# A change to a kernel

A Trainium2 kernel in raw Bass. Each change is traced through the code before it is run; then its result is given, and at the end why.

## The inputs

From the reference program:

~~~python
D_MODEL = 2048
BATCH = 1
SEQ = 256
DEPTH = 1
CHUNK = 64
Q_BLOCK = 128
N_BRANCH = 3
D_RNN = D_MODEL // 2
N_RNN_BLOCKS = 8
RNN_BLOCK = D_RNN // N_RNN_BLOCKS
CONV_WIDTH = 4
LRU_C = 8.0
N_HEADS = 8
HEAD_DIM = 128
D_ATTN = N_HEADS * HEAD_DIM
D_POOL = D_MODEL // 2
POOL_WINDOWS = (2, 4, 8, 16)
N_POOL_GROUPS = 4
POOL_GROUP = D_POOL // N_POOL_GROUPS
D_FF = ((-(-8 * D_MODEL // 3) + 255) // 256) * 256
NORM_EPS = 1e-6
IN_SIZES = (D_RNN, D_RNN, D_ATTN, D_ATTN, D_ATTN, N_HEADS, D_POOL, N_BRANCH * D_MODEL)
D_IN = D_RNN * 2 + D_ATTN * 3 + N_HEADS + D_POOL + N_BRANCH * D_MODEL
GRID_W = 64
A_Q_HEADS = 8
A_KV_HEADS = 2
A_GROUP = A_Q_HEADS // A_KV_HEADS
B_HEADS = 8
WIN_ROWS_MAX = 8
WIN_COLS = 16
A_WIDTH = A_Q_HEADS * HEAD_DIM
B_WIDTH = B_HEADS * HEAD_DIM
MIX_WIDTH = A_WIDTH + B_WIDTH
A_KV_WIDTH = A_KV_HEADS * HEAD_DIM
IN_WIDTH = A_WIDTH + 2 * A_KV_WIDTH + 3 * B_WIDTH
D_FF_2 = 4 * D_MODEL
PLE_DIM = 256
ROPE_THETA = 10000.0
def setup_inputs(seed=0):
    out = dict(first_inputs(seed))
    for name, value in second_inputs(seed + 1).items():
        if name != "x":
            out[name + "_2"] = value
    return out
def setup_inputs(seed=0):
    import zlib
    import numpy as np
    out = dict(_drawn_inputs(seed))
    spreads = {}
    factors = {'b_rg': 8.0,
     'b_ig': 8.0,
     'q_norm_2': 4.469,
     'k_norm_2': 3.49,
     'pre_ple_norm_2': 5.735,
     'rel_pos_bias_2': 3.885}
    for name, (base, spread) in spreads.items():
        noise = np.random.default_rng([zlib.crc32(name.encode()), seed]).standard_normal(out[name].shape)
        drawn = base * np.exp(spread * noise) if base else spread * noise
        out[name] = __import__('jax').numpy.asarray(drawn.astype(out[name].dtype))
    for name, factor in factors.items():
        out[name] = (out[name] * factor).astype(out[name].dtype)
    return out
~~~

## The kernel

This version passes the check below. Parts that the changes do not touch are left out, as marked.

~~~python
import math
from contextlib import ExitStack
import concourse.bass as bass
from concourse import mybir
F32 = mybir.dt.float32
F32R = mybir.dt.float32r
ALU = mybir.AluOpType
ACT = mybir.ActivationFunctionType
AX = mybir.AxisListType
ds = bass.ds
P = 128
T = 256
# ... lines 13 to 17 left out
KF = D_FF // P
# ... lines 19 to 23 left out
GATES_AT = 10
# ... lines 25 to 73 left out
def build(nc, w, xT, pT, columns, w_gates, w_pool, rel_bias, near_mask, causal_mask, rope_cos,
          rope_sin, rope_turn, inv_count, unit, outT):
    ctx = ExitStack()
    with ctx:
# ... lines 78 to 131 left out
        wgate = a_rnn.put("wgate", [P, 2 * P])
# ... lines 133 to 242 left out
        def tile_matmuls(pe, stage, dp, dt, tile, first_block, chunks, rhs, norm=None, tile_sem=None, between=None,
# ... lines 244 to 247 left out
            for c in range(chunks):
# ... lines 249 to 251 left out
                if between and c in between:
                    between[c]()
# ... lines 254 to 281 left out
        def scalar_split(act, stage, dp, k, ahead=RING):
# ... lines 283 to 288 left out
        def vector_split(dve, stage, dp, k, ahead=RING):
# ... lines 290 to 365 left out
        def h_chunk(c):
# ... lines 367 to 373 left out
        rnn_p = S("gates", "rnn_tensor")
        rnn_g = S("y2 y3 iu gl a2 b_in", "rnn_gpsimd")
        wgate_landed = sem("wgate_landed")
# ... lines 377 to 381 left out
        gates_done = {s: sem(f"{s}_gate_sigmoid") for s in ("rnn", "attn", "pool")}
# ... lines 383 to 404 left out
        kv_p = S("stat turn v", "kv_tensor")
        b2_v = S("g rstd cos sin sum q maxA nmaxA recipA p0A p1A sB maxB nmaxB recipB p0B p1B lowA",
                 "heads_vector")
        b2_a = S("square root e0A e1A pAT e0B e1B highA", "heads_scalar")
        b2_p = S("stat turn scoresA scoresB pTA outA", "heads_tensor")
        tail_v = S("vtok low", "tail_vector")
        tail_a = S("pT high", "tail_scalar")
        tail_p = S("pT vT out", "tail_tensor")
        b2_g = S("rbm", "heads_gpsimd")
        rbias_landed = sem("rbias_landed")
        sq_v = S("sq low", "mlp_vector")
        sq_a = S("high", "mlp_scalar")
        acc_zero = sem("acc_zeroed")
        acc_added = sem("acc_added")
        p_split = sem("p_split")
        ple_a = sem("ple_sigmoid")
        ple_v = sem("ple_gated")
        stored = sem("stored")
        x_landed = [sem(f"x_landed{n}") for n in range(4)]
        x_mixed = sem("x_mixed")
        x_mlped = sem("x_mlped")
        x_final = sem("x_final")
        post_gained = sem("post_gained")
        result_t = sem("result_scaled")
        result_v = sem("result_by_vector")
        result_g = sem("result_by_gpsimd")
        p_landed = sem("p_landed")
        block = ctx.enter_context(nc.Block())
        @block.sync
        def _(sp):
            def load(n, group):
                sp.dma_start(raw[:, n % RING, :], w[group, n % RING]).then_inc(landed[n % RING], 16)
            def load_x(n):
                c = slice(4 * n, 4 * n + 4)
                sp.dma_start(x[:, c, :], xT[:, c, :]).then_inc(x_landed[n], 16)
            sp.dma_start(cols[:, :], columns).then_inc(columns_landed, 16)
            load(0, 0)
            load_x(0)
            load_x(1)
            load_x(2)
            load(1, 0)
            load_x(3)
            load(2, 0)
            load(3, 0)
            sp.dma_start(ident[:, :], unit).then_inc(unit_landed, 16)
            with nc.sync.Fori(1, PIECES // RING) as g:
                for r in range(RING):
                    sp.wait_ge(split_done, g * RING + (r + 1 - RING))
                    load(r, g)
            for r in range(PIECES % RING):
                n = PIECES // RING * RING + r
                sp.wait_ge(split_done, n + 1 - RING)
                load(r, PIECES // RING)
            for first in range(0, KD, 2):
                c = slice(first, first + 2)
                sp.wait_ge(result_v, min(first + 2, RESULT_V))
                if first + 2 > RESULT_V:
                    sp.wait_ge(result_g, 2 * (first + 2 - RESULT_V))
                sp.dma_start(outT[:, c, :], x[:, c, :]).then_inc(stored, 16)
            sp.wait_ge(stored, KD // 2 * 16)
        @block.gpsimd
        def _(pool):
            def mul(dst, a, b, after, done):
                for s_, v in after:
                    pool.wait_ge(s_, v)
                nc.gpsimd.tensor_tensor(dst, a, b, ALU.mult).then_inc(*done)
            def log_sigmoid(buf, x_, factor, dst, done):
                B = lambda k: buf[:, k, :]
                count = [0]
                def step(ins):
                    count[0] += 1
                    ins.then_inc(done, 1)
                    pool.wait_ge(done, count[0])
                step(nc.gpsimd.tensor_tensor(B(5), B(4), B(4), ALU.mult))
                step(nc.gpsimd.tensor_scalar(B(6), B(5), 1.0 / 19.0, None, ALU.mult))
                for odd in (17, 15, 13, 11, 9, 7, 5, 3):
                    step(nc.gpsimd.tensor_scalar(B(6), B(6), 1.0 / odd, None, ALU.add))
                    step(nc.gpsimd.tensor_tensor(B(6), B(6), B(5), ALU.mult))
                step(nc.gpsimd.tensor_scalar(B(6), B(6), 1.0, -2.0 * factor, ALU.add, ALU.mult))
                step(nc.gpsimd.tensor_tensor(B(6), B(6), B(4), ALU.mult))
                step(nc.gpsimd.tensor_scalar(B(1), x_, 0.0, factor, ALU.min, ALU.mult))
                step(nc.gpsimd.tensor_tensor(dst, B(6), B(1), ALU.add))
                assert count[0] == LOG_SIGMOID_STEPS
            pool.wait_ge(vector_chain, LS_STEPS)
            log_sigmoid(ls, cols[:, COL["lam"]:COL["lam"] + 8], 8.0, decay[:, :], decay_log)
            nc.gpsimd.memset(total[:, :], 0.0).then_inc(even_added, 1)
            for k in range(KD // 2):
                pool.wait_ge(norms["mix1"].squared, 2 * k + 1)
                pool.wait_ge(even_added, k + 1)
                nc.gpsimd.tensor_tensor(total[:, :], total[:, :], four_squares(2 * k), ALU.add)\
                    .then_inc(even_added, 1)
            with nc.gpsimd.Fori(0, 8) as i:
                pool.dma_start(wgate[:, :], w_gates[i]).then_inc(wgate_landed, 16)
                mul(y2[:, :], ry[:, :], ry[:, :], [(tile_scaled, scaled("rnn", i * 4, 1))], rnn_g.done("y2"))
                mul(y3[:, :], y2[:, :], ry[:, :], [(rnn_g.sem, rnn_g.at("y2", i))], rnn_g.done("y3"))
                mul(iu[:, :], i_g[:, :], u[:, :], [(rnn_a.sem, rnn_a.at("i", i))], rnn_g.done("iu"))
                mul(gl[:, :], ry[:, :], sg[:, :], [(rnn_a.sem, rnn_a.at("gelu_sig", i))], rnn_g.done("gl"))
                mul(a2[:, :], a_t[:, :], a_t[:, :], [(rnn_a.sem, rnn_a.at("a", i))], rnn_g.done("a2"))
                mul(b_in[:, :], sq[:, :], iu[:, :], [(rnn_a.sem, rnn_a.at("sqrt", i)), (rnn_g.sem, rnn_g.at("iu", i))],
                    rnn_g.done("b_in"))
            pool.wait_ge(vector_chain, F_STEPS - 2)
            log_sigmoid(lf, lf[:, 0, :], 1.0, lf[:, 7, :], forget_log)
            pool.wait_ge(rnn_v.sem, rnn_v.at("low", 7))
            pool.dma_start(cmask[:, :, :], causal_mask).then_inc(const2_landed, 16)
            pool.wait_ge(const2_landed, 16)
            with nc.gpsimd.Fori(0, 8) as i:
                pool.wait_ge(att_a.sem, att_a.at("bias1", i))
                nc.gpsimd.tensor_tensor(biasm[:, :, :], bias[:, :, :], cmask[:, :, :], ALU.add)\
                    .then_inc(*att_g.done("biasm"))
            pool.wait_ge(att_v.sem, att_v.at("low", 7))
            pool.dma_start(inv[:, :, :], inv_count).then_inc(const3_landed, 16)
            pool.dma_start(wpool[:, :, :, :], w_pool).then_inc(const3_landed, 16)
            pool_steps = [0]
            def step(ins):
                pool_steps[0] += 1
                ins.then_inc(pooled_done, 1)
                pool.wait_ge(pooled_done, pool_steps[0])
            step(nc.gpsimd.memset(sums[:, :, :, :], 0.0))
            pool.wait_ge(poolx_pad, 1)
            pool.wait_ge(const3_landed, 32)
            for g in range(4):
                src = pool_x[:, 2 * g:2 * g + 2, :]
                for level in range(g + 1):
                    lag = 1 << level
                    dst = sums[:, level % 2, :, :]
                    step(nc.gpsimd.tensor_tensor(dst[:, :, 16:PADT], src[:, :, 16:PADT],
                                                 src[:, :, 16 - lag:PADT - lag], ALU.add))
                    src = dst
                means = sums[:, (g + 1) % 2, :, 16:PADT]
                for m in range(2):
                    step(nc.gpsimd.tensor_tensor(means[:, m, :], src[:, m, 16:PADT], inv[:, g, :], ALU.mult))
                step(nc.gpsimd.tensor_tensor(pooled[:, 2 * g:2 * g + 2, :], means,
                                             pool_x[:, 2 * g:2 * g + 2, 16:PADT], ALU.subtract))
            for o in range(KD):
                pool.wait_ge(branch_mul["pool_branch"], o + 1)
                nc.gpsimd.tensor_tensor(merged[:, o, :], merged[:, o, :], tmp[:, o % 2, :], ALU.add)\
                    .then_inc(merged_added, 1)
            add_squares(pool, norms["ffn1"])
            pool.wait_ge(norms["ffn1"].sums, 1)
            a, b_ = norms["final"], norms["mix2"]
            nc.gpsimd.memset(total[:, :], 0.0).then_inc(a.added, 2)
            nc.gpsimd.memset(total_g[:, :], 0.0).then_inc(b_.added, 2)
            with nc.gpsimd.Fori(0, 8) as i:
                for b in range(2):
                    for n, buf, into in ((a, sq2, total), (b_, sqg2, total_g)):
                        pool.wait_ge(n.squared, i * 2 + (b + 1))
                        pool.wait_ge(n.added, i * 2 + (b + 2))
                        nc.gpsimd.tensor_tensor(into[:, :], into[:, :], buf[:, b, :], ALU.add).then_inc(n.added, 1)
            pool.wait_ge(down_x, 16)
            for dst, src in ((cos_t[:, :], rope_cos), (sin_t[:, :], rope_sin), (turn[:, :], rope_turn),
                             (nmask[:, :, :], near_mask)):
                pool.dma_start(dst, src).then_inc(const4_landed, 16)
            pool.wait_ge(const4_landed, 64)
            with nc.gpsimd.Fori(0, 8) as i:
                pool.wait_ge(rbias_landed, i * 16 + 16)
                nc.gpsimd.tensor_tensor(rbm[:, :, :], rbias[:, :, :], nmask[:, :, :], ALU.add)\
                    .then_inc(*b2_g.done("rbm"))
            pool.wait_ge(tail_v.sem, tail_v.at("low", 7))
            pool.dma_start(p_raw[:, :, :], pT).then_inc(p_landed, 16)
            def update(n, src):
                pool.wait_ge(n.rstd, 1)
                for c in range(KD):
                    nc.gpsimd.tensor_tensor(src[:, c, :], src[:, c, :], rstd_x[:, :], ALU.mult)\
                        .then_inc(post_scaled, 1)
            pool.wait_ge(norms["mix2"].sums, 1)
            add_squares(pool, norms["mixed2"])
            update(norms["mixed2"], mix32)
            pool.wait_ge(x_mixed, 16)
            nc.gpsimd.memset(acc[:, :, :], 0.0).then_inc(acc_zero, 1)
            add_squares(pool, norms["mlped2"])
            update(norms["mlped2"], acc)
            add_squares(pool, norms["pled2"])
            pool.wait_ge(norms["pled2"].rstd, 1)
            for k, c in enumerate(range(RESULT_V, KD)):
                nc.gpsimd.tensor_tensor(e[:, c, :], e[:, c, :], rstd_x[:, :], ALU.mult).then_inc(result_g, 1)
                pool.wait_ge(result_g, 2 * k + 1)
                nc.gpsimd.tensor_tensor(x[:, c, :], x[:, c, :], e[:, c, :], ALU.add).then_inc(result_g, 1)
        POOL_STEPS = 1 + sum(g + 1 + 3 for g in range(4))
        POOLED = [1 + sum(k + 1 + 3 for k in range(g + 1)) for g in range(4)]
        @block.scalar
        def _(act):
            def split(stage, dp, k):
                scalar_split(act, stage, dp, k)
            def act_op(dst, src, fn, after, done, **kw):
                for s_, v in after:
                    act.wait_ge(s_, v)
                return nc.scalar.activation(dst, src, fn, **kw).then_inc(*done)
            act_op(ls[:, 3, :], ls[:, 2, :], ACT.Exp, [(vector_chain, LS_STEPS - 3)], (scalar_chain, 1),
# ... lines 593 to 608 left out
            def recurrence(i, first):
                dp, dt = i * 8, i * 4
                split("rnn", dp, 0)
                scalar_low(act, "rnn", dp, 1, 0)
                split("rnn", dp, 1)
                if first:
                    act.wait_ge(vector_chain, 3)
                    norm_root(act, norms["mix1"])
                split("rnn", dp, 2)
                scalar_low(act, "rnn", dp, 3, 1)
                split("rnn", dp, 3)
                split("rnn", dp, 4)
                act_op(r_g[:, :], psS[:, 0, :], ACT.Sigmoid, [(rnn_p.sem, rnn_p.at("gates", i))],
                       rnn_a.done("r"), bias=col("b_rg", i))
                act_op(i_g[:, :], psS[:, 1, :], ACT.Sigmoid, [], rnn_a.done("i"), bias=col("b_ig", i))
                act_op(sg[:, :], inner[:, :], ACT.Sigmoid, [(rnn_v.sem, rnn_v.at("inner", i))],
                       rnn_a.done("gelu_sig"), scale=2.0 * math.sqrt(2.0 / math.pi))
                act_op(a_t[:, :], r_g[:, :], ACT.Exp, [(rnn_a.sem, rnn_a.at("r", i))], rnn_a.done("a"),
                       scale=decay[:, ds(i, 1)])
                act_op(th[:, :], r_g[:, :], ACT.Tanh, [], rnn_a.done("th"), scale=decay[:, ds(i, 1)])
                scalar_low(act, "rnn", dp, 5, 2)
                split("rnn", dp, 5)
                split("rnn", dp, 6)
                act_op(sq[:, :], gap[:, :], ACT.Sqrt, [(rnn_v.sem, rnn_v.at("gap", i))], rnn_a.done("sqrt"),
                       scale=-1.0)
                scalar_low(act, "rnn", dp, 7, 3)
                split("rnn", dp, 7)
                for b in range(2):
                    act_op(gate[:, i * 2 + b, :], tsum[:, b, :], ACT.Sigmoid,
                           [(tile_scaled, scaled("rnn", dt, 2 + b))], (gates_done["rnn"], 1))
                act_op(y[:, i, 0:T], y_r[:, :], ACT.Copy, [(rnn_v.sem, rnn_v.at("y", i))], rnn_a.done("high"))
            recurrence(0, True)
            with nc.scalar.Fori(1, 8) as i:
                recurrence(i, False)
# ... lines 643 to 902 left out
        def _(dve):
# ... lines 904 to 962 left out
            def recurrence(i, first):
                dp, dt = i * 8, i * 4
                V = lambda name: (rnn_v.sem, rnn_v.at(name, i))
                split("rnn", dp, 0)
                if first:
                    vsum("rnn", dt, 0, tsum[:, 0, :])
                    split("rnn", dp, 1)
                    norm_rstd(dve, norms["mix1"])
                    dve.wait_ge(norms["mix1"].rstd, 1)
                    vector_scale(dve, "rnn", dt, None, 0, rx[:, 3:3 + T], tsum[:, 0, :])
                else:
                    vscaled("rnn", dt, 0, tsum[:, 0, :], rx[:, 3:3 + T])
                    split("rnn", dp, 1)
                ts(u[:, :], rx[:, 0:T], col("conv0", i), col("conv_b", i), ALU.mult, ALU.add,
                   [(tile_scaled, scaled("rnn", dt, 0))], rnn_v.done("conv0"))
                for k, (before, name) in enumerate((("conv0", "conv1"), ("conv1", "conv2"), ("conv2", "u")), 1):
                    stt(u[:, :], rx[:, k:k + T], col(f"conv{k}", i), u[:, :], ALU.mult, ALU.add,
                        [V(before)], rnn_v.done(name))
                split("rnn", dp, 2)
                vscaled("rnn", dt, 1, tsum[:, 1, :], ry[:, :])
                split("rnn", dp, 3)
                split("rnn", dp, 4)
                stt(inner[:, :], y3[:, :], 0.044715, ry[:, :], ALU.mult, ALU.add,
                    [(rnn_g.sem, rnn_g.at("y3", i))], rnn_v.done("inner"))
                vscaled("rnn", dt, 2, tsum[:, 0, :])
                split("rnn", dp, 5)
                stt(gap[:, :], a2[:, :], 1.0, th[:, :], ALU.add, ALU.mult,
                    [(rnn_g.sem, rnn_g.at("a2", i)), (rnn_a.sem, rnn_a.at("th", i))], rnn_v.done("gap"))
                split("rnn", dp, 6)
                vscaled("rnn", dt, 3, tsum[:, 1, :])
                split("rnn", dp, 7)
                dve.wait_ge(rnn_g.sem, rnn_g.at("b_in", i))
                nc.vector.tensor_tensor_scan(hid[:, :], a_t[:, :], b_in[:, :], 0.0, ALU.mult, ALU.add)\
                    .then_inc(*rnn_v.done("hid"))
                tt(y_r[:, :], gl[:, :], hid[:, :], ALU.mult, [V("hid")], rnn_v.done("y"))
                tt(y[:, i, T:2 * T], y_r[:, :], y[:, i, 0:T].bitcast(F32), ALU.subtract,
                   [(rnn_a.sem, rnn_a.at("high", i))], rnn_v.done("low"))
            recurrence(0, True)
            with nc.vector.Fori(1, 8) as i:
                recurrence(i, False)
# ... lines 1003 to 1009 left out
            def branch(stage, gates):
                muls = branch_mul[stage]
                first = stage == "rnn_branch"
                dve.wait_ge(gates_done[gates], 16)
                def tiles(i):
                    for t in range(4):
# ... lines 1016 to 1019 left out
                        dst = merged[:, o, :] if first else tmp[:, t % 2, :]
# ... lines 1021 to 1028 left out
                        elif not first:
# ... lines 1030 to 1032 left out
                if first:
# ... lines 1034 to 1037 left out
                if first:
# ... lines 1039 to 1240 left out
            dve.wait_ge(acc_zero, 1)
            for j in range(2):
                if j == 1:
                    tt(p_hl[:, :, T:2 * T], p_raw[:, :, :], p_hl[:, :, 0:T].bitcast(F32), ALU.subtract,
                       [(p_split, 1)], (p_split, 1))
                with nc.vector.Fori(0, 16) as i:
                    dp, dt = j * 128 + i * 4, j * 48 + i * 2
                    for b in range(2):
                        m = j * 32 + i * 2 + b
                        split("mlp", dp, 2 * b)
                        vscaled("mlp", dt, b, tsum[:, b, :], None)
                        stt(tmp[:, b, :], tsum[:, b, :], 0.0, tsum[:, b, :], ALU.max, ALU.mult,
                            [(tile_scaled, scaled("mlp", j * 32 + i * 2, b))], sq_v.done("sq"))
                        split("mlp", dp, 2 * b + 1)
                        tt(hidden2[:, i * 2 + b, T:2 * T], tmp[:, b, :], hidden2[:, i * 2 + b, 0:T].bitcast(F32),
                           ALU.subtract, [(sq_a.sem, sq_a.at("high", m))], sq_v.done("low"))
                with nc.vector.Fori(0, 8) as i:
                    dp, dt = j * 128 + i * 8, j * 48 + i * 2
                    for k in range(8):
                        if k % 4 == 3:
                            b = k // 4
                            vsum("mlp", dt, 32 + b, tsum[:, b, :])
                            tt(acc[:, i * 2 + b, :], acc[:, i * 2 + b, :], tsum[:, b, :], ALU.add,
                               [(tile_summed, summed("mlp", dt, 32 + b))], (acc_added, 1))
                        split("mlp", dp, 64 + k)
            for t in range(16):
                vsum("ple", 0, t, e[:, t, :])
                if t == 5:
                    norm_rstd(dve, norms["mlped2"], rstd_x)
                if t % 4 == 3:
                    split("ple", 0, t // 4)
                if t >= KD - EARLY:
                    c = t - (KD - EARLY)
                    tt(x[:, c, :], x[:, c, :], acc[:, c, :], ALU.add, [(post_scaled, KD + c + 1)], (x_mlped, 1))
                    if c > 1:
                        h_low(dve, norms["ple2"], 0, c - 2, col("pre_ple", c - 2))
            updated(norms["ple2"], norms["mlped2"], acc, KD, "pre_ple", x_mlped)
            def embed(i, last):
                for b in range(2):
                    if not last:
                        split("ple_gate", i * 4, 2 * b)
                    vscaled("ple_gate", i * 2, b, tsum[:, b, :])
                    if not last:
                        split("ple_gate", i * 4, 2 * b + 1)
                    tt(e[:, i * 2 + b, :], e[:, i * 2 + b, :], tmp[:, b, :], ALU.mult,
                       [(ple_a, i * 2 + (b + 1))], (ple_v, 1))
            with nc.vector.Fori(0, 7) as i:
                embed(i, False)
            embed(7, True)
            norm_rstd(dve, norms["pled2"], rstd_x)
            dve.wait_ge(norms["pled2"].rstd, 1)
            def scale_e(c):
                tt(e[:, c, :], e[:, c, :], rstd_x[:, :], ALU.mult, [], (result_t, 1))
            scale_e(0)
            for c in range(RESULT_V):
                if c + 1 < RESULT_V:
                    scale_e(c + 1)
                tt(x[:, c, :], x[:, c, :], e[:, c, :], ALU.add, [(result_t, c + 1)], (result_v, 1))
        @block.tensor
        def _(pe):
            mm = nc.tensor.matmul
            def tile(stage, dp, dt, t, first_piece, rhs, chunks=KD, norm=None, between=None, ready=None):
                tile_matmuls(pe, stage, dp, dt, t, first_piece * BLOCKS, chunks, rhs, norm, between=between,
                             ready=ready)
            def transposed(dst, src):
                return nc.tensor.transpose(dst, src, ident[:, :])
            pe.wait_ge(vector_chain, 2)
            def recurrence(i, first):
                dp, dt = i * 8, i * 4
                def gates():
                    pe.wait_ge(wgate_landed, i * 16 + 16)
                    pe.wait_ge(rnn_v.sem, rnn_v.at("u", i))
                    mm(psS[:, 0, :], wgate[:, 0:P], u[:, :], start=True, stop=True)
                    mm(psS[:, 1, :], wgate[:, P:2 * P], u[:, :], start=True, stop=True)\
                        .then_inc(*rnn_p.done("gates"))
                tile("rnn", dp, dt, 0, 0, h_chunk, norm=norms["mix1"] if first else None)
                tile("rnn", dp, dt, 1, 2, h_chunk)
                if first:
                    pe.wait_ge(even_added, KD // 2 + 1)
                    mm(psN[:, 0:T], ones[:, :], total[:, :], start=True, stop=False)
                    pe.wait_ge(odd_added, KD // 2 + 1)
                    mm(psN[:, 0:T], ones[:, :], total_g[:, :], start=False, stop=True)\
                        .then_inc(norms["mix1"].sums, 1)
                tile("rnn", dp, dt, 2, 4, h_chunk, between={GATES_AT: gates})
                tile("rnn", dp, dt, 3, 6, h_chunk)
            recurrence(0, True)
            with nc.tensor.Fori(1, 8) as i:
                recurrence(i, False)
            tile("forget", 0, 0, 0, 0, h_chunk)
            def branch_tiles(stage, i, between=((), ())):
                for t in range(4):
                    tile(stage, i * 4, i * 4, t, t, y_chunk, chunks=8, between=between[1] if t == between[0] else None)
            def forget_transposed():
                pe.wait_ge(unit_landed, 16)
                pe.wait_ge(vector_chain, F_STEPS)
                for b in range(2):
                    last = transposed(psV[:, b * P:(b + 1) * P], fcum[:, b * P:(b + 1) * P])
                last.then_inc(*forget_p.done("FT"))
            def branch(stage, ready, before):
                pe.wait_ge(*before)
                branch_tiles(stage, 0, (0, {7: lambda: pe.wait_ge(*ready)}))
                with nc.tensor.Fori(1, 3) as i:
                    branch_tiles(stage, i)
                if stage == "rnn_branch":
                    branch_tiles(stage, 3, (2, {4: forget_transposed}))
                else:
                    branch_tiles(stage, 3)
            branch("rnn_branch", (rnn_v.sem, rnn_v.at("low", 7)), (rnn_v.sem, rnn_v.at("low", 6)))
            with nc.tensor.Fori(0, 8) as i:
                dp, dt = i * 12, i * 6
                for t in range(3):
                    tile("attn", dp, dt, t, 2 * t, h_chunk)
                pe.wait_ge(tile_scaled, scaled("attn", dt, 1))
                for b in range(2):
                    last = mm(psS[:, b, :], qT[:, b * P:(b + 1) * P], kT[:, :], start=True, stop=True)
                last.then_inc(*att_p.done("scores"))
                pe.wait_ge(att_v.sem, att_v.at("fsel", i))
                mm(psF[:, 0, :], ones[:, :], fsel[:, :], start=True, stop=True).then_inc(*att_p.done("fk"))
                tile("attn", dp, dt, 3, 6, h_chunk)
                pe.wait_ge(tile_scaled, scaled("attn", dt, 2))
                for b in range(2):
                    last = transposed(psV[:, b * P:(b + 1) * P], vT[:, b * P:(b + 1) * P])
                last.then_inc(*att_p.done("vT"))
                tile("attn", dp, dt, 4, 8, h_chunk)
                pe.wait_ge(att_v.sem, att_v.at("p1", i))
                for b in range(2):
                    for kb_ in range(2):
                        last = transposed(psT[:, kb_, b * P:(b + 1) * P], pr[:, b, kb_ * P:(kb_ + 1) * P])
                last.then_inc(*att_p.done("pT"))
                tile("attn", dp, dt, 5, 10, h_chunk)
                pe.wait_ge(att_a.sem, att_a.at("prT", i))
                pe.wait_ge(att_v.sem, att_v.at("vtok", i))
                for b in range(2):
                    last = mm(psO[:, 0:T], vtok[:, b, :], prT[:, b, :], start=b == 0, stop=b == 1)
                last.then_inc(*att_p.done("out"))
            branch("attn_branch", (att_v.sem, att_v.at("low", 7)), (att_v.sem, att_v.at("low", 6)))
            with nc.tensor.Fori(0, POOLED_AFTER) as i:
                for b in range(2):
                    tile("pool", i * 4, i * 2, b, 2 * b, h_chunk)
            pe.wait_ge(const3_landed, 32)
            for g in range(4):
                pe.wait_ge(pooled_done, POOLED[g])
                if g == 3:
                    pe.wait_ge(pool_a.sem, pool_a.at("s1"))
                bank = (psS, psF, psT)[g % 3]
                for m in range(2):
                    for c in range(2):
                        last = mm(bank[:, m, :], wpool[:, g, c, m * P:(m + 1) * P], pooled[:, 2 * g + c, :],
                                  start=c == 0, stop=c == 1)
                last.then_inc(*pool_p.done(f"y{g}"))
            with nc.tensor.Fori(POOLED_AFTER, 8) as i:
                for b in range(2):
                    tile("pool", i * 4, i * 2, b, 2 * b, h_chunk)
            branch("pool_branch", (pool_v.sem, pool_v.at("l7")), (pool_v.sem, pool_v.at("l6")))
            tile("out", 0, 0, 0, 0, merged_chunk, ready=merged_low)
            tile("out", 0, 0, 1, 2, merged_chunk)
            with nc.tensor.Fori(1, 8) as i:
                for b in range(2):
                    tile("out", i * 4, i * 2, b, 2 * b, merged_chunk)
            tile("up", 0, 0, 0, 0, h_chunk, norm=norms["ffn1"])
            norm_tensor(pe, norms["ffn1"])
            tile("up", 0, 0, 1, 2, h_chunk)
            with nc.tensor.Fori(1, KF) as i:
                for b in range(2):
                    tile("up", i * 4, i * 2, b, 2 * b, h_chunk)
            pe.wait_ge(up_v.sem, up_v.at("low", KF - 2))
            def last_hidden():
                pe.wait_ge(up_v.sem, up_v.at("low", KF - 1))
            with nc.tensor.Fori(0, 2) as i:
                for t in range(8):
                    tile_matmuls(pe, "down", i * KF, i * 8, t, t * KF, KF, lambda c: hidden[:, c, :],
                                 between=None if t else {KF - 1: last_hidden})
# ... lines 1413 to 1438 left out
            def heads(j, m, dp, dt, with_tail, first=None):
# ... lines 1440 to 1460 left out
                if with_tail:
                    probabilities, values, product = tail(m - 1, j)
                    tile("mix", dp, dt, 2, 4, h_chunk, between={7: probabilities, 11: values})
                    tile("mix", dp, dt, 3, 6, h_chunk, between={2: product, 10: stat_and_turn})
                else:
                    tile("mix", dp, dt, 2, 4, h_chunk, between=first)
                    tile("mix", dp, dt, 3, 6, h_chunk, between={10: stat_and_turn})
                tile("mix", dp, dt, 4, 8, h_chunk, between={12: scores_a})
                tile("mix", dp, dt, 5, 10, h_chunk, between={9: scores_b, 12: probabilities_a})
# ... lines 1470 to 1473 left out
            for j in range(2):
                if j == 0:
                    tile("mix", 0, 0, 0, 0, h_chunk, norm=norms["mix2"])
                    block1_norms()
                else:
                    tile("mix", j * 36, j * 18, 0, 0, h_chunk)
                tile("mix", j * 36, j * 18, 1, 2, h_chunk)
# ... lines 1481 to 1503 left out
            tile("wo", 0, 0, 0, 0, lambda c: mixed[:, c, :],
                 between={5: probabilities, 7: last_global, 10: values, 14: product, 15: last_mixed})
# ... lines 1506 to 1510 left out
            tile("mlp", 0, 0, 0, 0, h_chunk, norm=norms["mlp2"])
            tile("mlp", 0, 0, 1, 2, h_chunk)
            for j in range(2):
                with nc.tensor.Fori(1 - j, 16) as i:
                    for b in range(2):
                        tile("mlp", j * 128 + i * 4, j * 48 + i * 2, b, 2 * b, h_chunk)
# ... lines 1517 to 1519 left out
                with nc.tensor.Fori(0, 8) as i:
                    for b in range(2):
                        tile("mlp", j * 128 + i * 8, j * 48 + i * 2, 32 + b, 64 + 4 * b,
                             lambda c: hidden2[:, c, :], chunks=32, between=None if b else {31: last_hidden})
# ... lines 1524 to 1528 left out
            tile("ple_gate", 0, 0, 0, 0, h_chunk, norm=norms["ple2"])
            tile("ple_gate", 0, 0, 1, 2, h_chunk)
            with nc.tensor.Fori(1, 8) as i:
                for b in range(2):
                    tile("ple_gate", i * 4, i * 2, b, 2 * b, h_chunk)
# ... lines 1534 to 1619 left out
def _arrays(inputs):
# ... lines 1621 to 1641 left out
    return {
# ... lines 1643 to 1646 left out
        "w_gates": np.ascontiguousarray(np.concatenate([A["w_rg"][0], A["w_ig"][0]], axis=2)),
# ... lines 1648 to 1651 left out
_ORDER = ["w", "xT", "pT", "columns", "w_gates", "w_pool", "rel_bias", "near_mask", "causal_mask", "rope_cos",
# ... lines 1653 to 1667 left out
~~~

## The check

Each version is built for the chip and then run in the instruction-level simulator with its race detector on. The run must end, and the outputs must be finite and agree with the reference within bounds. A version can fail by a data race, a semaphore race, a deadlock, NaN or inf, wrong values, a read of memory that it has not written, or a refusal by the build. The simulator fills memory that was never written with NaN and refuses most reads of bytes that still belong to an earlier tile. The race detector takes semaphore waits and drains, with what follows from them, as order. Queue order serves between TensorE's matmuls and transposes, except in the row-tile case below; on another engine it does not order a compute instruction's write after an earlier compute instruction's read, whatever the distance. It also counts as data races, when nothing orders them, two engines on one PSUM bank and 32-partition quadrant, reads included; two matmuls from different row tiles of one tiling mode into one bank and quadrant; and two Pool instructions in which different Q7 cores both read or both write the same 16 partitions, the cores being counted from each operand's start partition. A wait on an engine's compute instruction covers its earlier compute instructions. Most reads of SBUF or PSUM bytes last written under another tensor's name are refused, padding included.

## Change 1, to the kernel above

~~~diff
--- before.py
+++ after.py
@@ -485,6 +485,7 @@
                 step(nc.gpsimd.tensor_scalar(B(1), x_, 0.0, factor, ALU.min, ALU.mult))
                 step(nc.gpsimd.tensor_tensor(dst, B(6), B(1), ALU.add))
                 assert count[0] == LOG_SIGMOID_STEPS
+            pool.dma_start(wgate[:, :], w_gates[0]).then_inc(wgate_landed, 16)
             pool.wait_ge(vector_chain, LS_STEPS)
             log_sigmoid(ls, cols[:, COL["lam"]:COL["lam"] + 8], 8.0, decay[:, :], decay_log)
             nc.gpsimd.memset(total[:, :], 0.0).then_inc(even_added, 1)
@@ -493,8 +494,7 @@
                 pool.wait_ge(even_added, k + 1)
                 nc.gpsimd.tensor_tensor(total[:, :], total[:, :], four_squares(2 * k), ALU.add)\
                     .then_inc(even_added, 1)
-            with nc.gpsimd.Fori(0, 8) as i:
-                pool.dma_start(wgate[:, :], w_gates[i]).then_inc(wgate_landed, 16)
+            def recurrence(i):
                 mul(y2[:, :], ry[:, :], ry[:, :], [(tile_scaled, scaled("rnn", i * 4, 1))], rnn_g.done("y2"))
                 mul(y3[:, :], y2[:, :], ry[:, :], [(rnn_g.sem, rnn_g.at("y2", i))], rnn_g.done("y3"))
                 mul(iu[:, :], i_g[:, :], u[:, :], [(rnn_a.sem, rnn_a.at("i", i))], rnn_g.done("iu"))
@@ -507,6 +507,10 @@
             pool.wait_ge(rnn_v.sem, rnn_v.at("low", 7))
             pool.dma_start(cmask[:, :, :], causal_mask).then_inc(const2_landed, 16)
             pool.wait_ge(const2_landed, 16)
+            recurrence(0)
+            with nc.gpsimd.Fori(1, 8) as i:
+                pool.dma_start(wgate[:, :], w_gates[i]).then_inc(wgate_landed, 16)
+                recurrence(i)
             with nc.gpsimd.Fori(0, 8) as i:
                 pool.wait_ge(att_a.sem, att_a.at("bias1", i))
                 nc.gpsimd.tensor_tensor(biasm[:, :, :], bias[:, :, :], cmask[:, :, :], ALU.add)\
~~~

### Trace

1. Hunks in order.
- Hunk 1 adds, before the first Pool wait, `pool.dma_start(wgate[:, :], w_gates[0]).then_inc(wgate_landed, 16)`: SBUF `wgate`, semaphore `wgate_landed`.
- Hunk 2 turns `with nc.gpsimd.Fori(0, 8) as i:` and its wgate load into `def recurrence(i):`. The six `mul` lines become a function body, so nothing is issued at that place.
- Hunk 3 adds `recurrence(0)` and a `Fori(1, 8)` (load plus `recurrence(i)`) after `pool.wait_ge(const2_landed, 16)`, before the `biasm` loop.

2. Hunk 1, semaphore count. The Tensor engine waits `pe.wait_ge(wgate_landed, i * 16 + 16)`. The early load gives 16 for i = 0; the loop loads for i = 1..7 give 32 up to 128. The middle trip i = 4 needs 80: one early load plus four loop loads make 80. The total of eight loads is unchanged. The counts agree.

3. Hunk 1, bytes. `wgate` is `a_rnn.put("wgate", [P, 2 * P])`, and `w_gates[0]` is the same slice the old loop took at i = 0. Does the early write disturb another user? The arena's other lines are left out, so what shares that region is not visible; the printed code shows the gates matmuls as readers, and they wait for the load. The DMA runs between DRAM and SBUF, which is legal from the Pool queue.

4. Hunk 3, reload of `wgate` at trip i. Could it overwrite the weights while trip i - 1 still reads them? `recurrence(i - 1)` waits `(rnn_a.sem, rnn_a.at("i", i))` for its own trip, and ScalarE issues that sigmoid after the one that waits `rnn_p.at("gates", i)`, whose increment sits on the second gates matmul. The Trainium skill's TensorE page says matmuls complete in program order, so both reads are over. The Pool queue reaches the next load only after that wait. Closed by `[(rnn_a.sem, rnn_a.at("i", i))]`.

5. Hunk 2, the definition. `scaled` and `rnn_g.at` take a plain 0 as well as a loop index: the vector block calls its own `recurrence(0, True)` and then a `Fori(1, 8)` with the same helpers. The split into one call and seven trips is sound in itself. The operands of the six multiplies are unchanged.

6. Hunk 2 and hunk 3, position in the Pool stream. After the `total` additions, Pool now meets in order:
- `pool.wait_ge(vector_chain, F_STEPS - 2)`
- `log_sigmoid(lf, lf[:, 0, :], 1.0, lf[:, 7, :], forget_log)`
- `pool.wait_ge(rnn_v.sem, rnn_v.at("low", 7))`
- the `cmask` load and its wait
- only then `recurrence(0)`.

Does anything before `recurrence(0)` depend on its results? In the passing version all eight trips came before these waits.

7. What meets `rnn_v.at("low", 7)`? The increment is `rnn_v.done("low")` on the last `tt` of VectorE's `recurrence(7, False)`. VectorE must first finish `recurrence(0, True)`. There it issues `split("rnn", dp, 4)` and then
`stt(inner[:, :], y3[:, :], 0.044715, ry[:, :], ...` with `[(rnn_g.sem, rnn_g.at("y3", i))]`, i = 0.
`y3` for trip 0 is written only by Pool's `mul(y3[:, :], ...)` with `rnn_g.done("y3")`, now inside `recurrence(0)`, behind the wait of step 6. The `rnn_g` names printed in the Pool block are all done inside that function, so nothing else counts `rnn_g.sem` up.

8. The cycle by hand at trip 0: `rnn_g.sem` is 0. VectorE stands at the wait for y3 of trip 0 and never issues `inner`, so it never reaches `hid`, `y` or `low` of any trip. `rnn_v.sem` holds at most conv0, conv1, conv2 and u of trip 0. Pool needs the count for low of trip 7. Neither can move. Whether Pool stops still earlier, at `vector_chain` reaching `F_STEPS - 2`, rests on left-out lines; the later wait blocks it in any case.

9. The other engines. ScalarE's `act_op(sg[:, :], inner[:, :], ...)` waits `rnn_v.at("inner", 0)`, which is not issued, so it stops too. TensorE can run on to its gates matmul and some tiles, then stops for want of weights: VectorE and ScalarE no longer issue their later splits. The sync engine's reloads wait on `split_done` and stop as well. No other engine increments `rnn_g.sem`, so no schedule breaks the cycle.

10. Could another failure come earlier? Before the stop the only new instruction is the early load of step 3, which the gates matmuls wait for. The shifted `cmask` load and the later multiplies are never reached. The stall is certain on every schedule: Pool waits for the last recurrence trip of VectorE, which waits for Pool's first. The forecast is a deadlock.

Verdict before the run: it deadlocks (chance of passing: 2 in 100).

### Result

The version deadlocked.

~~~text
DeadlockException: Deadlock detected!
simulate(): machine quiescent with 26 timeline(s) still parked — deadlock:
  core 0 I-11037: parked on SemWait { wait: SyncWait { sync_type: semaphore, id: 105, ant_name: Some("split_done"), wait_mode: sem_ge_reg, wait_value: None, wait_reg: Some("SP_tmp_180") }, receive_overhead_ns: 0 }
  core 0 I-11310: parked on SemWait { wait: SyncWait { sync_type: semaphore, id: 108, ant_name: Some("tile_summed"), wait_mode: sem_ge_reg, wait_value: None, wait_reg: Some("PE_tmp_6389") }, receive_overhead_ns: 12 }
  core 0 I-302: parked on SemWait { wait: SyncWait { sync_type: semaphore, id: 118, ant_name: Some("vector_chain"), wait_mode: sem_ge_imm, wait_value: Some(14), wait_reg: None }, receive_overhead_ns: 35 }
[cut]
~~~

## Trying a fix

Steps 6 to 8 found this cycle. In the cut message, I-302's wait for `vector_chain` at 14 is likely Pool's `F_STEPS - 2`; I-11310 on `tile_summed` and I-11037 on `split_done` are the stalled TensorE and sync streams. All eight trips must precede that Pool wait.

~~~diff
--- before.py
+++ after.py
@@ -503,4 +503,8 @@
                 mul(b_in[:, :], sq[:, :], iu[:, :], [(rnn_a.sem, rnn_a.at("sqrt", i)), (rnn_g.sem, rnn_g.at("iu", i))],
                     rnn_g.done("b_in"))
+            recurrence(0)
+            with nc.gpsimd.Fori(1, 8) as i:
+                pool.dma_start(wgate[:, :], w_gates[i]).then_inc(wgate_landed, 16)
+                recurrence(i)
             pool.wait_ge(vector_chain, F_STEPS - 2)
             log_sigmoid(lf, lf[:, 0, :], 1.0, lf[:, 7, :], forget_log)
@@ -508,8 +512,4 @@
             pool.dma_start(cmask[:, :, :], causal_mask).then_inc(const2_landed, 16)
             pool.wait_ge(const2_landed, 16)
-            recurrence(0)
-            with nc.gpsimd.Fori(1, 8) as i:
-                pool.dma_start(wgate[:, :], w_gates[i]).then_inc(wgate_landed, 16)
-                recurrence(i)
             with nc.gpsimd.Fori(0, 8) as i:
                 pool.wait_ge(att_a.sem, att_a.at("bias1", i))
~~~

Pool again produces `y3` for trip 0 before any wait that depends on VectorE's later work, so the cycle is gone. The early `wgate` load stays, and eight loads still count to 128. Each reload follows the previous trip's wait on `rnn_a.at("i", i)`, after the gates matmuls. The remaining risk is that the early load lands in arena bytes that left-out lines still use for something else; this is unlikely for the first stage. Chance of passing: 88 in 100.

The patched version passed the check.

The run confirms that moving the eight trips ahead of both waits cures the deadlock; the patched version was not run on a chip. The split first trip and the early `wgate` load stay; the late place in Pool's stream is given up. "All eight trips must precede that Pool wait" goes beyond the printed lines: these require it for `rnn_v.at("low", 7)`, while for `F_STEPS - 2` it is a guess at left-out lines.

## Why change 1 failed

The rule comes from the code: a wait ends only when its increments have been issued, so no engine may wait for a result that needs its own later instructions. Before the change, Pool's `Fori(0, 8)` loop stood ahead of `rnn_v.at("low", 7)`, and that order protected these lines.

A chip would be harmed too (not run): the Trainium skill's page on hangs gives an unsatisfiable set of semaphore waits as a cause of a hang.

The trace in hindsight. The forecast was right. Steps 6 to 8 decided it. Step 9 is false in "then stops for want of weights": the message has a PE register wait on `tile_summed`, the count that VectorE's sums likely raise. With `ahead=RING` in the split helpers, the splits already made likely reach past trip 0.

Step 8 left open whether Pool stops earlier; I-302 makes that likely. The left-out VectorE lines remain unseen, and the claim in step 9 that no other engine increments `rnn_g.sem` rests on left-out lines too.

Step 3 left the arena's other users open. The patched version keeps the early load and passed, so the check found no conflict there; the arena's lines themselves remain unseen.

To carry over. When a block of one engine's instructions is moved later in its queue, list every wait it now stands behind and check that none needs a result that depends, directly or through other engines, on any instruction of that block.
